# A change to a kernel

A Trainium2 kernel in Tile. Each change is traced through the code before it is run; then its result is given, and at the end why.

## The inputs

From the reference program:

~~~python
D_MODEL = 1024
BATCH = 1
SEQ = 256
DEPTH = 1
CHUNK = 64
N_PAST_CHUNKS = 8
BAND = (N_PAST_CHUNKS + 1) * CHUNK
ATT_HEADS = 8
ATT_HEAD_DIM = 64
ATT_WIDTH = ATT_HEADS * ATT_HEAD_DIM
MAX_REL = 256
N_REL = 2 * MAX_REL + 1
DN_HEADS = 4
DN_HEAD_DIM = 128
DN_WIDTH = DN_HEADS * DN_HEAD_DIM
CONV_K = 4
D_FF = 4 * D_MODEL
EPS = 1e-6
SPLITS = [ATT_WIDTH, 2 * ATT_WIDTH, 3 * ATT_WIDTH,
          3 * ATT_WIDTH + 3 * DN_WIDTH,
          3 * ATT_WIDTH + 4 * DN_WIDTH,
          3 * ATT_WIDTH + 4 * DN_WIDTH + DN_HEADS]
IN_COLS = 3 * ATT_WIDTH + 4 * DN_WIDTH + 2 * DN_HEADS
RET_HEADS = 4
RET_DK = 128
RET_DV = 256
RET_CHUNK = 128
DIFF_HEADS = 4
DIFF_DK = 128
DIFF_DV = 256
Q_BLOCK = 128
ROPE_THETA = 10000.0
N_GROUPS = 4
EXPERTS_PER_GROUP = 8
N_EXPERTS = 32
TOP_K = 2
D_EXPERT = 512
MOE_BLOCK = 128
RET_QK = 512
RET_V = 1024
DIFF_QK = 1024
DIFF_V = 1024
IN_OFFSETS = (512, 1024, 2048, 3072, 4096, 5120, 6144, 7168)
D_IN = 8192
_drawn_inputs = setup_inputs
def setup_inputs(seed=0):
    out = dict(first_inputs(seed))
    for name, value in second_inputs(seed + 1).items():
        if name != "x":
            out[name + "_2"] = value
    return out
def setup_inputs(seed=0):
    import zlib
    import numpy as np
    out = dict(_drawn_inputs(seed))
    spreads = {}
    factors = {'norm_mix_2': 4.327,
     'lam_k2_2': 7.211,
     'diff_norm_2': 8.0,
     'norm_ffn_2': 3.318,
     'b_router_group_2': 4.919,
     'b_router_expert_2': 6.381,
     'norm_final_2': 2.945}
    for name, (base, spread) in spreads.items():
        noise = np.random.default_rng([zlib.crc32(name.encode()), seed]).standard_normal(out[name].shape)
        drawn = base * np.exp(spread * noise) if base else spread * noise
        out[name] = __import__('jax').numpy.asarray(drawn.astype(out[name].dtype))
    for name, factor in factors.items():
        out[name] = (out[name] * factor).astype(out[name].dtype)
    return out
~~~

## The kernel

This version passes the check below. Parts that the changes do not touch are left out, as marked.

~~~python
import math
from contextlib import ExitStack
import numpy as np
import concourse.bass as bass
import concourse.tile as tile
from concourse import mybir
F32 = mybir.dt.float32
F32R = mybir.dt.float32r
I32 = mybir.dt.int32
AF = mybir.ActivationFunctionType
OP = mybir.AluOpType
AX = mybir.AxisListType
PSUM = bass.MemoryType.PSUM
S = 256
D = 1024
EPS = 1e-6
BIG = 1.0e4
NEG = -1.0e30
ROUND = 12582912.0
PI_LO = 3.1415925
FILL = ((0, 0, 0, 0, 0, 0, 0, 2, 2, 2), (1, 1) * 8)
NRAW = 4
CHECK = 6
TI = 1
PIECES = ((0, 512), (512, 256), (768, 256))
LAST = ((0, 512, 0, 0, 4), (0, 512, 1, 0, 4), (512, 256, 0, 0, 4), (512, 256, 1, 0, 4), (768, 256, 0, 0, 4), (768, 256, 1, 0, 2), (768, 256, 1, 2, 2))
OUTER = 4
HK = (2, 3, 4)
TCP = (1, 1)
NRAW2 = 5
NRAW2H = 3
NRAW2B = 2
def two_pi():
    full = 2 * math.pi
    out = []
    for _ in range(3):
        c = np.float32(full)
        c = float((c.view(np.int32) & np.int32(-65536)).view(np.float32))
        out.append(c)
        full -= c
    return out
TWO_PI = two_pi()
COLS = {}
NCOL = 0
for _n, _w in (("mix", 8), ("conv", 48), ("att_q_gain", 1), ("att_k_gain", 1), ("dnout", 1), ("attout", 4), ("ffn", 8), ("c", 8),
               ("nmix", 8), ("nffn", 8), ("dnorm", 2), ("nfin", 8), ("lam1", 2), ("lam2", 2), ("bada", 48)):
    COLS[_n] = NCOL
    NCOL += _w
def consts():
# ... lines 50 to 53 left out
    for l in range(7):
        s = 1 << l
        same = (i[:, None] // (2 * s)) == (i[None, :] // (2 * s))
        b.append(1.0 * (same & ((i[:, None] // s) % 2 == 1) & ((i[None, :] // s) % 2 == 0)))
    g = []
    j = np.arange(128)[:, None]
    q = np.arange(384)[None, :]
    rel = np.where(q < 256, q - j, q - 256 - j)
    for h in range(4):
        lg = math.log(1.0 - 2.0 ** (-5.0 - h))
        g.append(np.where(rel >= 0, np.exp(lg * np.maximum(rel, 0)) * 128.0 ** -0.5, 0.0))
    g.append(np.where(low, 0.0, NEG))
    inv = np.float32(10000.0) ** (-np.arange(0, 128, 2, dtype=np.float32) / np.float32(128))
    g.append(np.concatenate([inv, inv])[:, None])
    g.append(np.where(i < 64, 1.0, -1.0)[:, None])
    one = np.ones((128, 1))
    m = [one * np.arange(1, 65), one * np.arange(32, 0, -1) / 64.0, one * np.arange(4, 0, -1), 1.0 * (i[:, None] < i[None, :])]
    return [np.ascontiguousarray(np.concatenate(x, 1), dtype=np.float32) for x in (a, b, g, m)]
class Build:
    def __init__(self, ctx, tc, d, out, dbg=None, stop=99):
        self.ctx, self.tc, self.nc, self.d, self.out, self.dbg, self.stop = ctx, tc, tc.nc, d, out, dbg, stop
        self.n = 0
        self.pending = []
    def pool(self, name, bufs, space=None, ctx=None, side=None):
        kw = {"space": space} if space is not None else {}
        if side:
            kw["side"] = side
        return (ctx or self.ctx).enter_context(self.tc.tile_pool(name=name, bufs=bufs, **kw))
    def t(self, pool, shape, tag, dt=F32, bufs=None):
        self.n += 1
        kw = {"bufs": bufs} if bufs else {}
        return pool.tile(shape, dt, name=f"{tag}_{self.n}", tag=tag, **kw)
    def acc(self):
        return self.t(self.ps_a, [128, 512], "acc")
    def mis(self):
        return self.t(self.ps_m, [128, 512], "mis")
    def mis4(self):
        return self.mis().rearrange("p (h i) -> p h i", h=4)
    def dump(self, name, ap):
        if self.dbg is not None and name in self.dbg:
            self.nc.sync.dma_start(self.dbg[name], ap)
    def warm(self, n, bank=None):
        ps = (bank or self.mis)()
        for _ in range(n):
            self.nc.tensor.matmul(ps[:, 0:128], self.ones, self.ones, start=True, stop=True)
    def fill(self, n=1):
        for _ in range(n):
            while self.pending:
                try:
                    next(self.pending[0])
                    break
                except StopIteration:
                    self.pending.pop(0)
    def split(self, raw):
        nc = self.nc
        pool = self.sps[self.nsplit % len(self.sps)]
        self.nsplit += 1
        hi = self.t(pool, [128, 1024], "hi", F32R)
        lo = self.t(pool, [128, 1024], "lo", F32R)
        nc.scalar.copy(hi, raw)
        nc.vector.tensor_sub(lo, raw, hi.bitcast(F32))
        return hi, lo
    def pieces(self, W, c0, halves=(0, 1)):
        for half in halves:
            raw = self.t(self.raw, [128, 4, 512], "raw")
            self.nc.sync.dma_start(raw, W[half * 512:(half + 1) * 512, c0:c0 + 512].rearrange("(k p) c -> p k c", p=128))
            for pc in range(2):
                hi, lo = self.split(raw[:, 2 * pc:2 * pc + 2, :].rearrange("p k c -> p (k c)"))
                for kk in range(2):
                    yield half * 4 + pc * 2 + kk, hi[:, kk * 512:(kk + 1) * 512], lo[:, kk * 512:(kk + 1) * 512]
    def gemm_t(self, W, c0, xt, bank=None):
        nc = self.nc
        xh, xl = xt
        banks = [(bank or self.acc)() for _ in range(2)]
        for k, hi, lo in self.pieces(W, c0):
            for cb in range(4):
                o = banks[cb // 2][:, (cb % 2) * 256:(cb % 2 + 1) * 256]
                w = slice(cb * 128, (cb + 1) * 128)
                nc.tensor.matmul(o, hi[:, w], xh[:, k, :], start=(k == 0 and cb % 2 == 0), stop=False, skip_group_check=True)
                nc.tensor.matmul(o, hi[:, w], xl[:, k, :], start=False, stop=False, skip_group_check=True)
                nc.tensor.matmul(o, lo[:, w], xh[:, k, :], start=False, stop=(k == 7), skip_group_check=True)
        return [b.rearrange("p (c s) -> p c s", c=2) for b in banks]
    def gemm_b(self, W, c0, xt, outer=0, halves=(0, 1), bank=None, hook=None):
# ... lines 137 to 139 left out
        ps = self.pieces(W, c0, halves)
        def steps():
            n = 4 * len(halves) - outer
            for _ in range(n):
                p = next(ps)
                for t in range(2):
                    yield t, p
            rest = list(ps)
            for t in range(2):
                for i, p in enumerate(rest):
                    if t == 1 and hook:
                        hook(i, banks)
                    yield t, p
        k0, k1 = halves[0] * 4, halves[-1] * 4 + 3
        for t, (k, hi, lo) in steps():
            ts = slice(t * 128, (t + 1) * 128)
            o = banks[t]
            nc.tensor.matmul(o, xh[:, k, ts], hi, start=(k == k0), stop=False)
            nc.tensor.matmul(o, xh[:, k, ts], lo, start=False, stop=False)
            nc.tensor.matmul(o, xl[:, k, ts], hi, start=False, stop=(k == k1))
        return banks
    def rsqrt(self, pool, v, tag):
        y = self.t(pool, list(v.shape), tag + "y")
        self.nc.gpsimd.tensor_tensor(y, v, self.mhalf[:, 0:v.shape[1]], op=OP.pow)
        return y
    def rstd(self, pool, ss, scale, tag):
        v = self.t(pool, list(ss.shape), tag + "v")
        self.nc.vector.tensor_scalar(v, ss, scale, EPS, op0=OP.mult, op1=OP.add)
        return self.rsqrt(pool, v, tag)
    def sq_part(self, ss, x, t, half, n=512):
        scr = self.t(self.sm, [128, 512], "sqs", bufs=1)
        row = x[:, t, :] if len(x.shape) == 3 else x
        self.nc.scalar.activation(scr[:, 0:n], row[:, half * n:(half + 1) * n], AF.Square, accum_out=ss[:, t, half:half + 1])
    def row_rstd(self, ss):
        nc = self.nc
        v = self.t(self.sm, [128, 2], "rrs")
        nc.vector.reduce_sum(v, ss, axis=AX.X)
        return self.rstd(self.sm, v, 1.0 / D, "rr")
    def across(self, r, pool, tag):
        nc = self.nc
        ps = self.acc()
        for t in range(2):
            nc.tensor.matmul(ps[:, t * 128:(t + 1) * 128], r[:, t:t + 1].to_broadcast([128, 128]), self.ident, start=True, stop=True)
        o = self.t(pool, [128, 256], tag)
        nc.vector.tensor_copy(o, ps[:, :256])
        return o
    def xt(self):
        return (self.t(self.xtp, [128, 8, 256], "xh", F32R), self.t(self.xtp, [128, 8, 256], "xl", F32R))
    def part_T(self, src, t, k0, gains, xt, bank=None):
# ... lines 189 to 194 left out
        if gains is None:
            nc.scalar.copy(xh[:, k0:k0 + 4, ts], ps)
            nc.vector.tensor_sub(xl[:, k0:k0 + 4, ts], ps, xh[:, k0:k0 + 4, ts].bitcast(F32))
            return
        f = self.t(self.sm, [128, 4, 128], "pf")
        nc.vector.tensor_mul(f, ps, gains[:, k0:k0 + 4, None].to_broadcast([128, 4, 128]))
        nc.scalar.copy(xh[:, k0:k0 + 4, ts], f)
        nc.vector.tensor_sub(xl[:, k0:k0 + 4, ts], f, xh[:, k0:k0 + 4, ts].bitcast(F32))
    def setup(self):
        nc, d = self.nc, self.d
        T = self.t
        self.cst = self.pool("cst", 1)
        self.xp = self.pool("xp", 1)
        self.raw = self.pool("raw", NRAW)
        self.sm = self.pool("sm", 2)
        self.right = ExitStack()
        self.xtp = self.pool("xt", 2, ctx=self.right, side="right")
        self.sp = self.pool("sp", 3, ctx=self.right, side="right")
        self.adap_ctx = ExitStack()
        self.adap = self.pool("adap", 1, ctx=self.adap_ctx, side="right")
        self.ps_a = self.pool("ps_a", 4, PSUM)
        self.ps_m = self.pool("ps_m", 4, PSUM)
        x = T(self.xp, [128, 2, 1024], "x")
        nc.sync.dma_start(x[:, 0, :], d["x"][0, 0:128, :])
        ca = T(self.cst, [128, 128], "ca")
        nc.scalar.dma_start(ca, d["cst_a"])
        self.ident = ca
        nc.sync.dma_start(x[:, 1, :], d["x"][0, 128:256, :])
        cols = T(self.cst, [128, NCOL], "cols")
        nc.scalar.dma_start(cols, d["cols"])
        self.col = lambda name, i=0, n=1: cols[:, COLS[name] + i:COLS[name] + i + n]
        bc = T(self.cst, [128, 44], "bc")
        nc.scalar.dma_start(bc, d["small"].to_broadcast([128, 44]))
        self.bc = bc
        self.ones = T(self.cst, [128, 128], "ones")
        nc.vector.memset(self.ones, 1.0)
        self.mhalf = T(self.cst, [128, 32], "mhalf")
        nc.vector.memset(self.mhalf, -0.5)
        self.sc = T(self.cst, [128, 8], "sc")
        return x
    def block1(self, x, ctx):
        nc, d = self.nc, self.d
        T = self.t
        p1 = self.pool("p1", 1, ctx=ctx)
        p2 = self.pool("p2", 2, ctx=ctx)
        W = d["w_in"][0]
        mix = self.col("mix", 0, 8)
        ss = T(self.sm, [128, 2, 2], "ss")
        xt = self.xt()
        for half in range(2):
            for t in range(2):
                self.part_T(x[:, t, half * 512:(half + 1) * 512], t, 4 * half, mix, xt)
        cb = T(p1, [128, 10 * 128], "cb")
        triu, Mv, MT = cb[:, 0:128], cb[:, 128:256], cb[:, 256:384]
        lev = [cb[:, (3 + l) * 128:(4 + l) * 128] for l in range(7)]
        nexpa = T(p1, [128, 4], "nexpa")
        nc.scalar.activation(nexpa, self.bc[:, 0:4], AF.Exp)
        cw = T(p1, [128, 48], "cw")
        nc.vector.tensor_scalar(cw, self.col("conv", 0, 48), 0.5, None, op0=OP.mult)
        gqk = T(p1, [128, 1], "gqk")
        nc.vector.scalar_tensor_tensor(gqk, self.col("att_q_gain"), 64.0 ** -0.5, self.col("att_k_gain"), op0=OP.mult, op1=OP.mult)
        gc = T(p1, [128, 8], "gc")
        nc.vector.tensor_copy(gc[:, 0:4], self.col("attout", 0, 4))
        nc.vector.tensor_copy(gc[:, 4:8], self.col("dnout").to_broadcast([128, 4]))
        idb = self.ident[:, None, :].to_broadcast([128, 4, 128])
        cT = [None] * 3
        dtok = {}
        def conv(s):
            banks = self.gemm_t(W, 1536 + 512 * s, xt)
            ct = T(p1, [128, 4, 256], f"cT{s}")
            cT[s] = ct
            for b in range(2):
                pre = T(p2, [128, 2, 259], "pre")
                nc.gpsimd.memset(pre[:, :, 0:3], 0.0)
                nc.vector.tensor_mul(pre[:, :, 3:259], banks[b], rrow2)
                for i in range(2):
                    h = 2 * b + i
                    o = ct[:, h, :]
                    w = lambda j: cw[:, j * 12 + s * 4 + h:j * 12 + s * 4 + h + 1]
                    nc.scalar.mul(o, pre[:, i, 0:256], w(0))
                    for j in range(1, 4):
                        nc.vector.scalar_tensor_tensor(o, pre[:, i, j:j + 256], w(j), o, op0=OP.mult, op1=OP.add)
                y = ct[:, 2 * b:2 * b + 2, :]
                th = T(p2, [128, 2, 256], "sq")
                nc.scalar.activation(th, y, AF.Tanh)
                nc.vector.scalar_tensor_tensor(y, th, 1.0, y, op0=OP.add, op1=OP.mult)
        def l2(s):
            ssd = T(p1, [128, 2, 4], f"ssd{s}")
            for t in range(2):
                ps = self.mis4()
                for h in range(4):
                    nc.tensor.transpose(ps[:, h, :], cT[s][:, h, t * 128:(t + 1) * 128], self.ident)
                o = T(p1, [128, 4, 128], f"qk{s}{t}")
                nc.scalar.copy(o, ps)
                sq = T(p2, [128, 4, 128], "sq")
                nc.gpsimd.tensor_mul(sq, o, o)
                nc.vector.reduce_sum(ssd[:, t, :], sq, axis=AX.X)
                dtok[s, t] = o
            rdd = self.rstd(p1, ssd.rearrange("p b c -> p (b c)"), 1.0, f"ssd{s}").rearrange("p (b c) -> p b c", b=2)
            if s == 0:
                nc.vector.tensor_scalar(rdd, rdd, 128.0 ** -0.5, None, op0=OP.mult)
            for t in range(2):
                o = dtok[s, t]
                nc.gpsimd.tensor_mul(o, o, rdd[:, t, :, None].to_broadcast([128, 4, 128]))
                ps = self.mis4()
                for h in range(4):
                    nc.tensor.transpose(ps[:, h, :], o[:, h, :], self.ident)
                nc.scalar.copy(cT[s][:, :, t * 128:(t + 1) * 128], ps)
        def ab_load():
            rawab = T(self.raw, [128, 8, 128], "raw")
            nc.sync.dma_start(rawab, W[:, 3464:3592].rearrange("(k p) c -> p k c", p=128))
            return self.split(rawab.rearrange("p k c -> p (k c)"))
        def ab_gemm(hi, lo):
            pab = self.mis()
            for k in range(8):
                w = slice(k * 128, (k + 1) * 128)
                nc.tensor.matmul(pab[:, :256], hi[:, w], xt[0][:, k, :], start=(k == 0), stop=False)
                nc.tensor.matmul(pab[:, :256], hi[:, w], xt[1][:, k, :], start=False, stop=False)
                nc.tensor.matmul(pab[:, :256], lo[:, w], xt[0][:, k, :], start=False, stop=(k == 7))
            abT = T(p1, [128, 256], "abT")
            nc.vector.tensor_mul(abT, pab[:, :256], rrow)
            pab = self.mis()
            for t in range(2):
                nc.tensor.transpose(pab[:, t * 128:(t + 1) * 128], abT[:, t * 128:(t + 1) * 128], self.ident)
            ab = T(p1, [128, 2, 8], "ab")
            nc.vector.tensor_copy(ab, pab[:, :256].rearrange("p (t c) -> p t c", t=2)[:, :, 120:128])
            return ab
        g = T(p1, [128, 2, 4], "g")
        beta = T(p1, [128, 2, 4], "beta")
        def decay_gates(ab):
            z = T(p1, [128, 2, 4], "z")
            nc.vector.tensor_add(z, ab[:, :, 0:4], self.bc[:, None, 4:8].to_broadcast([128, 2, 4]))
            az = T(p1, [128, 2, 4], "az")
            nc.vector.scalar_tensor_tensor(az, z, -1.0, z, op0=OP.mult, op1=OP.min)
            nc.vector.tensor_scalar(beta, ab[:, :, 4:8], -85.0, None, op0=OP.max)
            nc.scalar.activation(beta, beta, AF.Exp, scale=-1.0)
            nc.scalar.activation(az, az, AF.Exp)
            nc.scalar.activation(az, az, AF.Ln, bias=1.0)
            nc.vector.scalar_tensor_tensor(z, z, 0.0, az, op0=OP.max, op1=OP.add)
            nc.vector.scalar_tensor_tensor(g, z, -1.0, nexpa[:, None, :].to_broadcast([128, 2, 4]), op0=OP.mult, op1=OP.mult)
            nc.vector.tensor_scalar(beta, beta, 1.0, None, op0=OP.add)
            nc.vector.reciprocal(beta, beta)
            self.dump("g", g)
            self.dump("beta", beta)
        U, Dm, A, attT, vb = [], [], [], [], [None, None]
        kt = T(p1, [128, 4, 128], "kt")
        qd = T(p1, [128, 4, 128], "qd")
        be = T(p1, [128, 4], "be")
        kf = T(p1, [128, 4], "kf")
        Lt = []
        def decays(t):
            psd = self.mis()
            nc.tensor.matmul(psd[:, 0:4], triu, g[:, t, :], start=True, stop=True)
            dec = T(p2, [128, 4], "dec")
            nc.vector.tensor_copy(dec, psd[:, 0:4])
            R = self.mis4()
            for h in range(4):
                nc.tensor.matmul(R[:, h, :], g[:, t, h:h + 1].to_broadcast([128, 128]), triu, start=True, stop=True)
            L = T(p2, [128, 4, 128], "L")
            LT = T(p2, [128, 4, 128], "LT")
            for h in range(4):
                nc.vector.scalar_tensor_tensor(L[:, h, :], R[:, h, :], dec[:, h:h + 1], Mv, op0=OP.subtract, op1=OP.max)
            nc.scalar.activation(L, L, AF.Exp, scale=-1.0)
            for h in range(4):
                nc.vector.scalar_tensor_tensor(LT[:, h, :], R[:, h, :], dec[:, h:h + 1], MT, op0=OP.subtract, op1=OP.min)
            nc.scalar.activation(LT, LT, AF.Exp)
            if t == 0:
                nc.vector.tensor_sub(kf, R[:, :, 127], dec)
                nc.scalar.activation(kf, kf, AF.Exp)
            else:
                nc.scalar.activation(qd, R, AF.Exp)
                nc.scalar.activation(be, dec, AF.Exp)
                nc.vector.tensor_mul(be, be, beta[:, t, :])
            Lt.append((L, LT))
        def gram(t):
            L, kT = Lt[t][0], cT[1]
            ts = slice(t * 128, (t + 1) * 128)
            kk = self.mis4()
            for h in range(4):
                nc.tensor.matmul(kk[:, h, :], kT[:, h, ts], kT[:, h, ts], start=True, stop=True)
            for h in range(4):
                nc.vector.scalar_tensor_tensor(L[:, h, :], kk[:, h, :], beta[:, t, h:h + 1], L[:, h, :], op0=OP.mult, op1=OP.mult)
            A.append(L)
        def intra(t):
            LT, qT, kT = Lt[t][1], cT[0], cT[1]
            ts = slice(t * 128, (t + 1) * 128)
            if t == 0:
                nc.gpsimd.tensor_mul(kt, dtok[1, 0], kf[:, :, None].to_broadcast([128, 4, 128]))
            else:
                nc.gpsimd.tensor_mul(qd, qd, qT[:, :, 128:256])
            kq = self.mis4()
            for h in range(4):
                nc.tensor.matmul(kq[:, h, :], kT[:, h, ts], qT[:, h, ts], start=True, stop=True)
            nc.vector.tensor_mul(LT, kq, LT)
            attT.append(LT)
        def values(t):
            pv = self.mis4()
            for h in range(4):
                nc.tensor.transpose(pv[:, h, :], cT[2][:, h, t * 128:(t + 1) * 128], self.ident)
            v = T(p2, [128, 4, 128], "vb")
            nc.vector.tensor_mul(v, pv, beta[:, t, :, None].to_broadcast([128, 4, 128]))
            vb[t] = v
        def level(l, t):
            B = T(p2, [128, 4, 128], "B")
            nc.gpsimd.tensor_mul(B, A[t], lev[l][:, None, :].to_broadcast([128, 4, 128]))
            w = self.mis4()
            if l == 0:
                U.append(T(p2, [128, 4, 128], "U"))
                Dm.append(T(p2, [128, 4, 128], "D"))
                for h in range(4):
                    nc.tensor.transpose(w[:, h, :], B[:, h, :], self.ident)
                nc.vector.tensor_sub(U[t], idb, w)
                nc.gpsimd.tensor_sub(Dm[t], idb, B)
                return
            for h in range(4):
                nc.tensor.matmul(w[:, h, :], B[:, h, :], U[t][:, h, :], start=True, stop=True)
            Ws = T(p2, [128, 4, 128], "Ws")
            nc.scalar.copy(Ws, w)
            u = self.mis4()
            for h in range(4):
                nc.tensor.matmul(u[:, h, :], Dm[t][:, h, :], Ws[:, h, :], start=True, stop=True)
            if l < 6:
                dd = self.mis4()
                for h in range(4):
                    nc.tensor.matmul(dd[:, h, :], Ws[:, h, :], Dm[t][:, h, :], start=True, stop=True)
            nc.vector.tensor_sub(U[t], U[t], u)
            if l < 6:
                nc.vector.tensor_sub(Dm[t], Dm[t], dd)
        def mm4(lhs, rhs):
            o = self.mis4()
            for h in range(4):
                nc.tensor.matmul(o[:, h, :], lhs[:, h, :], rhs[:, h, :], start=True, stop=True)
            return o
        sd = T(p1, [128, 2, 4], "sd")
        odn = []
        def scan():
            vn = T(p2, [128, 4, 128], "D")
            nc.scalar.copy(vn, mm4(U[0], vb[0]))
            s1 = T(p1, [128, 4, 128], "s1")
            nc.scalar.copy(s1, mm4(kt, vn))
            rr = T(p2, [128, 4, 128], "Ws")
            nc.vector.tensor_mul(rr, mm4(cT[1][:, :, 128:256], s1), be[:, :, None].to_broadcast([128, 4, 128]))
            nc.gpsimd.tensor_sub(rr, vb[1], rr)
            vn1 = T(p2, [128, 4, 128], "D")
            nc.scalar.copy(vn1, mm4(U[1], rr))
            for t in range(2):
                if t == 0:
                    o = mm4(attT[0], vn)
                else:
                    o = self.mis4()
                    for h in range(4):
                        nc.tensor.matmul(o[:, h, :], qd[:, h, :], s1[:, h, :], start=True, stop=False)
                        nc.tensor.matmul(o[:, h, :], attT[1][:, h, :], vn1[:, h, :], start=False, stop=True)
                os = T(p2, [128, 4, 128], "B")
                nc.scalar.copy(os, o)
                scr = T(p2, [128, 4, 128], "Ws")
                nc.gpsimd.tensor_mul(scr, os, os)
                nc.vector.reduce_sum(sd[:, t, :], scr, axis=AX.X)
                odn.append(os)
        tok = {}
        sqk = T(p1, [128, 2, 2, 8], "sqk")
        def qk_gemm(i):
            banks = self.gemm_b(W, 512 * i, xt)
            for t in range(2):
                o = T(p1, [128, 8, 64], f"qk{i}{t}")
                nc.scalar.mul(o, banks[t].rearrange("p (h c) -> p h c", h=8), r[:, t:t + 1])
                sq = T(p2, [128, 8, 64], "sq")
                nc.gpsimd.tensor_mul(sq, o, o)
                nc.vector.reduce_sum(sqk[:, i, t, :], sq, axis=AX.X)
                tok[i, t] = o
        aT = [None, None]
        def qk_norm():
            rqk = self.rstd(p1, sqk.rearrange("p a b c -> p (a b c)"), 1.0 / 64, "sqk").rearrange("p (a b c) -> p a b c", a=2, b=2)
            for i in range(2):
                o = T(p1, [128, 4, 256], f"aT{i}")
                for t in range(2):
                    nc.gpsimd.tensor_mul(tok[i, t], tok[i, t], rqk[:, i, t, :, None].to_broadcast([128, 8, 64]))
                    ps = self.mis4()
                    f = tok[i, t].rearrange("p h c -> p (h c)")
                    for pr in range(4):
                        nc.tensor.transpose(ps[:, pr, :], f[:, pr * 128:(pr + 1) * 128], self.ident)
                    if i == 0:
                        nc.scalar.copy(o[:, :, t * 128:(t + 1) * 128], ps)
                    else:
                        nc.scalar.mul(o[:, :, t * 128:(t + 1) * 128], ps, gqk)
                aT[i] = o
        v = [T(p1, [128, 512], f"v{t}") for t in range(2)]
        def v_gemm():
            banks = self.gemm_b(W, 1024, xt)
            for t in range(2):
                nc.scalar.mul(v[t], banks[t], r[:, t:t + 1])
# ... lines 486 to 488 left out
        def head(h):
            if h == 0:
                oa.extend(T(p1, [128, 512], f"qk0{t}") for t in range(2))
            if h % 2 == 0:
                bias2[0] = T(p2, [128, 2, 256], "bias")
                nc.scalar.dma_start(bias2[0], d["rel_rows"][h:h + 2].rearrange("h p c -> p h c"))
                nc.gpsimd.memset(bias2[0][0:64, :, 192:256], NEG)
            bias = bias2[0][:, h % 2, :]
            pr, r0 = h // 2, 64 * (h % 2)
            sc = self.mis()
            s = T(p2, [128, 384], "pre")
            mx = T(p2, [128, 2], "mx")
            for t in range(2):
# ... lines 502 to 532 left out
        def att_rms():
            so = T(p1, [128, 2], "so")
            for t in range(2):
                scr = T(p2, [128, 512], "sq")
                nc.scalar.activation(scr, oa[t], AF.Square, accum_out=so[:, t:t + 1])
                self.dump(f"oa{t}", oa[t])
            return self.rstd(p1, so, 1.0 / 512, "so")
        gt = []
        def gate_gemm():
            banks = self.gemm_b(W, 3072, xt)
            for t in range(2):
                o = T(p1, [128, 512], f"gt{t}")
                nc.scalar.activation(o, banks[t], AF.Tanh, scale=rh[:, t:t + 1])
                nc.vector.scalar_tensor_tensor(o, o, 1.0, banks[t], op0=OP.add, op1=OP.mult)
                gt.append(o)
        def dn_out():
            rd = self.rstd(p1, sd.rearrange("p a b -> p (a b)"), 1.0 / 128, "sd").rearrange("p (a b) -> p a b", a=2)
            for t in range(2):
                o = odn[t]
                nc.gpsimd.tensor_mul(o, o, rd[:, t, :, None].to_broadcast([128, 4, 128]))
                o = o.rearrange("p h c -> p (h c)")
                nc.vector.scalar_tensor_tensor(o, o, rh[:, t:t + 1], gt[t], op0=OP.mult, op1=OP.mult)
                odn[t] = o
                self.dump(f"on{t}", o)
        ab = ab_load()
        for half in range(2):
            for t in range(2):
                self.sq_part(ss, x, t, half)
        r = self.row_rstd(ss)
        rrow = self.across(r, p1, "rrow")
        rrow2 = rrow[:, None, :].to_broadcast([128, 2, 256])
        rh = T(p1, [128, 2], "rh")
        nc.vector.tensor_scalar(rh, r, 0.5, None, op0=OP.mult)
        ab = ab_gemm(*ab)
        self.modulation()
        conv(1)
        nc.sync.dma_start(cb, d["cst_b"])
        decay_gates(ab)
        for t in range(2):
            decays(t)
        l2(1)
        for t in range(2):
            gram(t)
        for l in range(7):
            for t in range(2):
                level(l, t)
            self.fill(FILL[0][l])
        conv(0)
        l2(0)
        for t in range(2):
            intra(t)
        self.dump("qT", cT[0])
        self.dump("kT", cT[1])
        qk_gemm(0)
        self.fill(FILL[0][7])
        qk_gemm(1)
        self.fill(FILL[0][8])
        conv(2)
        self.dump("vT", cT[2])
        values(0)
        values(1)
        self.fill(FILL[0][9])
        v_gemm()
        scan()
        qk_norm()
        ct = self.xt()
        for h in range(8):
            head(h)
        gate_gemm()
        dn_out()
        for t in range(2):
            self.part_T(odn[t], t, 4, gc, ct, self.acc)
        out = [self.gemm_b(d["w_out"][0], half * 512, ct, halves=(1,)) for half in range(2)]
        ra = att_rms()
        ss = T(self.sm, [128, 2, 2], "ss")
        zt = self.xt()
        for half in range(2):
            hs = slice(half * 512, (half + 1) * 512)
            for t in range(2):
                nc.vector.tensor_add(x[:, t, hs], x[:, t, hs], out[half][t])
            banks = self.gemm_b(d["w_out"][0], half * 512, ct, outer=(half == 1), halves=(0,), bank=self.mis)
            for t in range(2):
                nc.vector.scalar_tensor_tensor(x[:, t, hs], banks[t], ra[:, t:t + 1], x[:, t, hs], op0=OP.mult, op1=OP.add)
                self.part_T(x[:, t, hs], t, 4 * half, self.col("ffn", 0, 8), zt, self.acc)
# ... lines 617 to 619 left out
    def ffn(self, x, zt, ss, ctx):
        nc, d = self.nc, self.d
        T = self.t
        p2 = self.pool("f2", 2, ctx=ctx)
        W2 = d["w_ff2"][0]
        r = self.row_rstd(ss)
        r2 = T(self.sm, [128, 2], "r2")
        nc.vector.tensor_mul(r2, r, r)
        accs = [self.acc() for _ in range(4)]
        def up(s):
            banks = self.gemm_t(d["w_ff1"][0], 512 * s, zt, bank=self.mis)
            self.fill(FILL[1][2 * s])
            zh = T(p2, [128, 2, 512], "zh", F32R)
            zl = T(p2, [128, 2, 512], "zl", F32R)
            for b in range(2):
                ps = banks[b].rearrange("p c s -> p (c s)")
                z = T(p2, [128, 512], "z")
                nc.scalar.activation(z, ps, AF.Relu)
                nc.gpsimd.tensor_mul(z, z, z)
                nc.scalar.copy(zh[:, b, :], z)
                nc.vector.tensor_sub(zl[:, b, :], z, zh[:, b, :].bitcast(F32))
            return zh, zl
        nxt = up(0)
        for s in range(8):
            zh, zl = nxt
            if s < 7:
                nxt = up(s + 1)
            pcs = []
            for half in range(2):
                raw = T(self.raw, [128, 2, 1024], "raw")
                r0 = 512 * s + 256 * half
                nc.sync.dma_start(raw, W2[r0:r0 + 256, :].rearrange("(k p) c -> p k c", p=128))
                for kk in range(2):
                    pcs.append((half * 2 + kk, raw[:, kk, :]))
            self.fill(FILL[1][2 * s + 1])
            if s < 7:
                steps = [(k, raw, [(t, c) for t in range(2) for c in range(2)]) for k, raw in pcs]
                steps = ((k, self.split(raw), tc) for k, raw, tc in steps)
            else:
                sp = [self.split(raw) for _, raw in pcs]
                steps = [(k, sp[k], [(t, c)]) for c in range(2) for t in range(2) for k in range(4)]
            for k, (hi, lo), tcs in steps:
                for t, c in tcs:
                    o = (k % 2) * 256 + t * 128
                    zs, ls = zh[:, k // 2, o:o + 128], zl[:, k // 2, o:o + 128]
                    cs = slice(c * 512, (c + 1) * 512)
                    a = accs[t * 2 + c]
                    nc.tensor.matmul(a, zs, hi[:, cs], start=(s == 0 and k == 0), stop=False)
                    nc.tensor.matmul(a, zs, lo[:, cs], start=False, stop=False)
                    nc.tensor.matmul(a, ls, hi[:, cs], start=False, stop=(s == 7 and k == 3))
        ss = T(self.sm, [128, 2, 2], "ss")
        for c in range(2):
            cs = slice(c * 512, (c + 1) * 512)
            for t in range(2):
                nc.vector.scalar_tensor_tensor(x[:, t, cs], accs[t * 2 + c], r2[:, t:t + 1], x[:, t, cs], op0=OP.mult, op1=OP.add)
                self.sq_part(ss, x, t, c)
        self.dump("x2", x)
        return ss
    def raw_T(self, x):
        banks = []
        for kp in range(4):
            ps = self.mis().rearrange("p (k s) -> p k s", k=2)
            for t in range(2):
                for kk in range(2):
                    k = 2 * kp + kk
                    self.nc.tensor.transpose(ps[:, kk, t * 128:(t + 1) * 128], x[:, t, k * 128:(k + 1) * 128], self.ident)
            banks.append(ps)
        return banks
# ... lines 688 to 706 left out
    def rows(self, cols, o):
        nc = self.nc
        for half in range(2):
            ps = self.acc()
            for k in range(4):
                j = half * 4 + k
                nc.tensor.matmul(ps[:, k * 128:(k + 1) * 128], cols[:, j:j + 1].to_broadcast([128, 128]), self.ident, start=True, stop=True)
            nc.scalar.copy(o[:, half * 512:(half + 1) * 512], ps)
        return o
    def modulation(self):
        nc = self.nc
        th = self.t(self.cst, [128, 8], "scth")
        nc.scalar.activation(th, self.col("c", 0, 8), AF.Tanh, scale=0.5)
        nc.vector.scalar_tensor_tensor(self.sc, th, 1.0, self.col("c", 0, 8), op0=OP.add, op1=OP.mult)
        nc.vector.tensor_scalar(self.sc, self.sc, 0.5, None, op0=OP.mult)
        self.mod = [self.t(self.cst, [128, 8], f"mod{i}") for i in range(6)]
        self.pending = [self.ada(i) for i in range(6)]
    def scale_of(self, gain, sc, tag):
        o = self.t(self.cst, [128, 8], tag)
        self.nc.vector.scalar_tensor_tensor(o, sc, 1.0, gain, op0=OP.add, op1=OP.mult)
        return o
    def block2(self, x, ss, inner, outer):
        nc, d = self.nc, self.d
        T = self.t
# ... lines 731 to 734 left out
        W = d["w_in_2"][0]
# ... lines 736 to 780 left out
        def roped(c0, o):
            banks = self.gemm_t(W, c0, xt)
            for b in range(2):
                bank = banks[b]
                m2 = T(p2, [128, 2, 256], "m2")
                m1 = T(p2, [128, 2, 256], "m1")
                nc.vector.tensor_mul(m2[64:128], bank[0:64], sin[0:64, None, :].to_broadcast([64, 2, 256]))
                nc.vector.tensor_mul(m2[0:64], bank[64:128], sin[64:128, None, :].to_broadcast([64, 2, 256]))
                nc.vector.tensor_mul(m1, bank, cos[:, None, :].to_broadcast([128, 2, 256]))
                nc.gpsimd.tensor_add(o[:, 2 * b:2 * b + 2, :], m1, m2)
            return o
        def tokens(c0, n, tag):
            o = [T(p1, [128, 512 * n], f"{tag}{t}") for t in range(2)]
            for s in range(n):
                banks = self.gemm_b(W, c0 + 512 * s, xt)
                for t in range(2):
                    nc.scalar.copy(o[t][:, s * 512:(s + 1) * 512], banks[t])
            return o
# ... lines 799 to 895 left out
        def gates(c0, tag):
            o = T(q1, [128, 8, 256], tag)
            for s in range(2):
                banks = self.gemm_t(W, c0 + 512 * s, xt)
                for b in range(2):
                    nc.scalar.activation(o[:, 4 * s + 2 * b:4 * s + 2 * b + 2, :], banks[b], AF.Tanh, scale=0.5)
            return o
# ... lines 903 to 933 left out
        def update(t, s, b, banks):
            c = slice(s * 512 + b * 256, s * 512 + (b + 1) * 256)
            m = T(self.sm, [128, 512], "pf")[:, 0:256]
            nc.vector.tensor_mul(m, banks[t][:, b * 256:(b + 1) * 256], self.g1[:, c])
            nc.vector.tensor_add(x[:, t, c], x[:, t, c], m)
            self.sq_part(ss, x, t, 2 * s + b, 256)
        def turn(t, s, b):
            k0 = 4 * s + 2 * b
            ps = self.mis4()
            for k in range(2):
                nc.tensor.transpose(ps[:, k, :], x[:, t, (k0 + k) * 128:(k0 + k + 1) * 128], self.ident)
            if TCP[t]:
                nc.scalar.copy(zT[:, k0:k0 + 2, t * 128:(t + 1) * 128], ps[:, 0:2, :])
            else:
                nc.vector.tensor_copy(zT[:, k0:k0 + 2, t * 128:(t + 1) * 128], ps[:, 0:2, :])
        def logits(t, s):
            for k in range(4 * s, 4 * s + 4):
                nc.tensor.matmul(pl[t][:, 0:36], zT[:, k, t * 128:(t + 1) * 128], self.wr[:, k, :], start=(k == 0), stop=(k == 7))
        def first(i, banks):
            if i == 0:
                for b in range(2):
                    update(0, 1, b, banks)
            if i in HK[0:2]:
                turn(0, 1, HK.index(i))
            if i == HK[2]:
                logits(0, 1)
# ... lines 960 to 988 left out
    def moe_setup(self):
        nc, d = self.nc, self.d
        T = self.t
# ... lines 992 to 1011 left out
    def choose(self, t):
        nc = self.nc
        T = self.t
# ... lines 1015 to 1035 left out
    def route(self):
        nc = self.nc
        T = self.t
        p1 = self.m0
        M = self.M
        pp = self.mis()
        nc.tensor.matmul(pp[:, 0:32], self.striu, M[:, 0, :], start=True, stop=True)
        nc.tensor.matmul(pp[:, 32:64], self.ones, M[:, 0, :], start=True, stop=False)
        nc.tensor.matmul(pp[:, 32:64], self.striu, M[:, 1, :], start=False, stop=True)
        P = self.P = T(p1, [128, 2, 32], "P")
        nc.vector.scalar_tensor_tensor(P, pp[:, 0:64].rearrange("p (t e) -> p t e", t=2), 1.0, M, op0=OP.add, op1=OP.mult)
    def weights(self):
        nc = self.nc
        T = self.t
# ... lines 1050 to 1083 left out
    def moe(self, x, ctx):
        nc, d = self.nc, self.d
        T = self.t
# ... lines 1087 to 1096 left out
            def slot():
                nonlocal n
                tiles = [T(pool, [128, w], tag) for pool, tag, w in slots[n % len(slots)]]
                n += 1
                return tiles if len(tiles) == 2 else [tiles[0][:, 0:1024], tiles[0][:, 1024:2048], tiles[0]]
            def put(sl, c):
                f = c.shape[1] // 2
                if len(sl) == 3:
                    nc.sync.dma_start(sl[2].rearrange("p (f c) -> p f c", f=2 * f), c)
                else:
                    for h in range(2):
                        nc.sync.dma_start(sl[h].rearrange("p (f c) -> p f c", f=f), c[:, h * f:(h + 1) * f, :])
# ... lines 1109 to 1137 left out
        def load():
            return ahead.pop(0) if ahead else next(loads)
# ... lines 1140 to 1166 left out
        def slots_T(j, G):
            pg = self.mis()
            pw = self.mis()
            for t in range(2):
                nc.tensor.transpose(pg[:, t * 128:(t + 1) * 128], G[t].bitcast(F32), self.ident)
                nc.tensor.matmul(pw[:, 0:2], G[t].bitcast(F32), self.Wm[:, t, 2 * j:2 * j + 2], start=(t == 0), stop=(t == 1))
            GT = T(p2, [128, 256], "GT", F32R)
            nc.scalar.copy(GT, pg[:, :256])
            ws = T(p2, [128, 1], "ws")
            nc.vector.tensor_copy(ws[0:64], pw[0:64, 0:1])
            nc.vector.tensor_copy(ws[64:128], pw[64:128, 1:2])
            return GT, ws
# ... lines 1179 to 1187 left out
            def up():
                o = self.acc()
                for i, half, raw in [(i, half, load()) for i in range(2) for half in range(2)]:
                    for kk in range(4):
                        k = half * 4 + kk
                        nc.tensor.matmul(o[i * 64:(i + 1) * 64, :], xg[:, k, i * 64:(i + 1) * 64], raw[kk // 2][:, kk % 2 * 512:(kk % 2 + 1) * 512],
                                         start=(k == 0), stop=(k == 7))
                return o
# ... lines 1196 to 1280 left out
    def piece(self, q, c0, n, py, GT, yacc, fs, nf, g2, yf):
        nc = self.nc
        T = self.t
# ... lines 1284 to 1303 left out
    def overflow(self, p1, p2, x, yacc):
        nc, d, tc = self.nc, self.d, self.tc
        T = self.t
        P, Wm, cnt, r3, a2, sh2, iota = self.P, self.Wm, self.cnt, self.r3, self.a2, self.sh2, self.iota
        most = nc.values_load(cnt[0:1, 32:33], min_val=0, max_val=256)
        with tc.If(most > 64):
            with tc.For_i(0, 32, 1) as e:
                n = nc.values_load(cnt[0:1, bass.ds(e, 1)], min_val=0, max_val=256)
                with tc.If(n > 64):
# ... lines 1313 to 1317 left out
                    def part(name, k):
                        src = d[name][0, bass.ds(e, 1)]
                        src = src.rearrange("o (p f) c -> p (o f) c", f=4) if name == "w_exp_down_2" else src.rearrange("o (k p) c -> p (o k) c", p=128)
                        w = T(self.sm, [128, 512], "sqs", bufs=1)
                        if name == "w_exp_down_2":
                            nc.gpsimd.dma_start(w, src[:, k // 2, (k % 2) * 512:(k % 2 + 1) * 512])
                        else:
                            nc.gpsimd.dma_start(w, src[:, k, :])
                        return w
                    for b in range(1, 4):
                        G, Gr = [], []
                        for t in range(2):
# ... lines 1330 to 1332 left out
                            nc.vector.tensor_scalar(o, iota, sh, None, op0=OP.is_equal)
                            G.append(o)
                            o = T(p2, [128, 64], f"Gr{t}", bufs=1)
                            nc.vector.tensor_scalar(o, G[t].bitcast(F32), r3[:, t:t + 1], None, op0=OP.mult)
                            Gr.append(o)
                        pw = self.mis()
                        pg = self.mis()
# ... lines 1340 to 1343 left out
                        GT = T(p2, [64, 256], "GT", F32)
# ... lines 1345 to 1354 left out
                        for name in ("w_exp_gate_2", "w_exp_up_2"):
                            o = self.acc()
                            for k in range(8):
                                nc.tensor.matmul(o[0:64, :], xg[:, k, :], part(name, k), start=(k == 0), stop=(k == 7))
                            pr.append(o)
                        th = T(self.sm, [64, 512], "pf")
                        nc.scalar.activation(th, pr[0][0:64, :], AF.Tanh, scale=0.5)
                        nc.vector.scalar_tensor_tensor(th, th, 1.0, pr[0][0:64, :], op0=OP.add, op1=OP.mult)
                        nc.vector.scalar_tensor_tensor(th, th, ws, pr[1][0:64, :], op0=OP.mult, op1=OP.mult)
                        pt = self.mis()
                        for f in range(4):
                            nc.tensor.transpose(pt[:, f * 64:(f + 1) * 64], th[:, f:512:4], self.ident[0:64, 0:64])
                        hT = T(self.sm, [128, 512], "pf")[:, 0:256]
                        nc.scalar.copy(hT, pt[:, 0:256])
                        hT = hT.rearrange("p (f s) -> p f s", f=4)
                        for c in range(2):
                            ccs = slice(c * 512, (c + 1) * 512)
                            py = self.acc()
                            for f in range(4):
                                nc.tensor.matmul(py[0:64, :], hT[:, f, :], part("w_exp_down_2", 2 * f + c), start=(f == 0), stop=(f == 3))
                            y = T(self.sm, [64, 512], "pf")
                            nc.vector.tensor_copy(y, py[0:64, :])
                            for t in range(2):
                                pc = self.mis()
                                nc.tensor.matmul(pc, GT[:, t * 128:(t + 1) * 128], y, start=True, stop=True)
                                nc.vector.tensor_add(yacc[t][:, ccs], yacc[t][:, ccs], pc)
    def run(self):
        x = self.setup()
        self.sps, self.nsplit = [self.sp] * 3, 0
        with ExitStack() as c:
            zt, ss = self.block1(x, c)
        if self.stop <= 1:
            self.adap_ctx.close()
            return self.right.close()
        dense = ExitStack()
        self.sps, self.nsplit = [self.sp] * 3 + [self.pool("sp1", 1, ctx=dense, side="right")], 0
        with ExitStack() as c:
            ss = self.ffn(x, zt, ss, c)
        if self.stop <= 2:
            dense.close()
            self.adap_ctx.close()
            return self.right.close()
        dense.close()
        self.sps, self.nsplit = [self.sp] * 3 + [self.pool("sp1", 1, ctx=dense, side="right")], 0
        self.block2(x, ss, ExitStack(), dense)
        dense.close()
        self.adap_ctx.close()
        if self.stop > 3:
            with ExitStack() as c:
                self.moe(x, c)
        self.right.close()
def layout(inputs):
    a = {k: np.ascontiguousarray(v) for k, v in inputs.items()}
    rr = a.pop("rel_bias")
    win = np.lib.stride_tricks.sliding_window_view(rr[0, :, ::-1], 256, axis=1)
    a["rel_rows"] = np.ascontiguousarray(win[:, 1:129][:, ::-1])
# ... lines 1411 to 1423 left out
def build(tc, d, out, dbg=None, stop=99):
    with ExitStack() as ctx:
        Build(ctx, tc, d, out, dbg, stop).run()
def kernel(**inputs):
    import concourse.bacc as bacc
    from concourse.bass_utils import run_bass_kernel_spmd
    nc = bacc.Bacc("TRN2", target_bir_lowering=False, num_devices=1)
    arrays = {f"in_{n}": a for n, a in layout(inputs).items()}
    d = {n[3:]: nc.dram_tensor(n, a.shape, mybir.dt.from_np(a.dtype), kind="ExternalInput").ap() for n, a in arrays.items()}
    out = nc.dram_tensor("out_0_dram", (1, S, D), F32, kind="ExternalOutput").ap()
    with tile.TileContext(nc) as tc:
        build(tc, d, out)
    return run_bass_kernel_spmd(nc, [arrays], core_ids=[0]).results[0]["out_0_dram"]
~~~

## The check

Each version is built for the chip and then run in the instruction-level simulator with its race detector on. The run must end, and the outputs must be finite and agree with the reference within bounds. A version can fail by a data race, a semaphore race, a deadlock, NaN or inf, wrong values, a read of memory that it has not written, or a refusal by the build. The simulator fills memory that was never written with NaN and refuses most reads of bytes that still belong to an earlier tile. Tile gives a tile its slot at its first write; tiles of one tag take their slots in the order in which the code first writes them, while other ready work may be reordered; a deadlock over slots is found when the kernel is built.

## Change 1, to the kernel above

~~~diff
--- before.py
+++ after.py
@@ -21,6 +21,9 @@
 FILL = ((0, 0, 0, 0, 0, 0, 0, 2, 2, 2), (1, 1) * 8)
 NRAW = 4
 CHECK = 6
+ORDER = (6,) * 11
+TAPS = ((1, 0),)
+POOL = (1, 8, 21, 29, 30, 31, 33, 35, 37, 42)
 TI = 1
 PIECES = ((0, 512), (512, 256), (768, 256))
 LAST = ((0, 512, 0, 0, 4), (0, 512, 1, 0, 4), (512, 256, 0, 0, 4), (512, 256, 1, 0, 4), (768, 256, 0, 0, 4), (768, 256, 1, 0, 2), (768, 256, 1, 2, 2))
@@ -111,7 +114,8 @@
         hi = self.t(pool, [128, 1024], "hi", F32R)
         lo = self.t(pool, [128, 1024], "lo", F32R)
         nc.scalar.copy(hi, raw)
-        nc.vector.tensor_sub(lo, raw, hi.bitcast(F32))
+        (nc.gpsimd if self.total in POOL else nc.vector).tensor_sub(lo, raw, hi.bitcast(F32))
+        self.total += 1
         return hi, lo
     def pieces(self, W, c0, halves=(0, 1)):
         for half in halves:
@@ -273,7 +277,7 @@
                     w = lambda j: cw[:, j * 12 + s * 4 + h:j * 12 + s * 4 + h + 1]
                     nc.scalar.mul(o, pre[:, i, 0:256], w(0))
                     for j in range(1, 4):
-                        nc.vector.scalar_tensor_tensor(o, pre[:, i, j:j + 256], w(j), o, op0=OP.mult, op1=OP.add)
+                        (nc.gpsimd if (s, h) in TAPS else nc.vector).scalar_tensor_tensor(o, pre[:, i, j:j + 256], w(j), o, op0=OP.mult, op1=OP.add)
                 y = ct[:, 2 * b:2 * b + 2, :]
                 th = T(p2, [128, 2, 256], "sq")
                 nc.scalar.activation(th, y, AF.Tanh)
@@ -573,26 +577,21 @@
         l2(1)
         for t in range(2):
             gram(t)
+        todo = [lambda: conv(0), lambda: l2(0), lambda: [intra(t) for t in range(2)], lambda: qk_gemm(0), lambda: self.fill(FILL[0][7]),
+                lambda: qk_gemm(1), lambda: self.fill(FILL[0][8]), lambda: conv(2), lambda: [values(t) for t in range(2)],
+                lambda: self.fill(FILL[0][9]), v_gemm]
+        def steps(l):
+            for i, a in enumerate(ORDER):
+                if a == l:
+                    todo[i]()
         for l in range(7):
             for t in range(2):
                 level(l, t)
             self.fill(FILL[0][l])
-        conv(0)
-        l2(0)
-        for t in range(2):
-            intra(t)
+            steps(l)
         self.dump("qT", cT[0])
         self.dump("kT", cT[1])
-        qk_gemm(0)
-        self.fill(FILL[0][7])
-        qk_gemm(1)
-        self.fill(FILL[0][8])
-        conv(2)
         self.dump("vT", cT[2])
-        values(0)
-        values(1)
-        self.fill(FILL[0][9])
-        v_gemm()
         scan()
         qk_norm()
         ct = self.xt()
@@ -1380,7 +1379,7 @@
                                 nc.vector.tensor_add(yacc[t][:, ccs], yacc[t][:, ccs], pc)
     def run(self):
         x = self.setup()
-        self.sps, self.nsplit = [self.sp] * 3, 0
+        self.sps, self.nsplit, self.total = [self.sp] * 3, 0, 0
         with ExitStack() as c:
             zt, ss = self.block1(x, c)
         if self.stop <= 1:
~~~

### Trace

1. The hunks in order.
 - Constants: `ORDER` (eleven 6s), `TAPS = ((1, 0),)` and `POOL` (ten indices, 1 to 42). They touch no buffer.
 - `split`: the subtraction into `lo` (tag "lo", pools `sp` and `sp1`, F32R [128, 1024]) goes to GpSimd when `self.total` is in `POOL`, and a counter is added.
 - `conv`: the three tap instructions for s=1, h=0 go to GpSimd. They touch `pre` (tag "pre"), `cw` and `ct`.
 - `block1`: eleven calls move into the list `todo`, called by `steps(l)`. Two dumps now come later in the code.
 - `run`: `self.total` starts at 0.

2. Is the counter set before its first read? `x = self.setup()` comes first, and `setup` is printed from its first line to `return x` with no call of `split`. The next line sets `self.sps, self.nsplit, self.total = [self.sp] * 3, 0, 0`. The first `split` is then `ab_load()` in `block1`. The later resets write only `self.sps` and `self.nsplit`, so `total` keeps counting through the feed-forward part and `block2`. That is a Python number at build time, so nothing at run time depends on it.

3. Which splits move? `ab_load` takes total 0, on Vector. `conv(1)` calls `gemm_t`, whose `pieces` does two halves times two `pc`, so four splits: total 1 (Pool), 2, 3, 4 (Vector). The later indices 8, 21, 29, 30, 31, 33, 35, 37 and 42 fall wherever the count stands. `ada` is left out, and whether it splits cannot be read, so the exact owners stay unknown. What matters is whether every possible call of `split` has operands that GpSimd can reach.

4. Are the split operands legal for GpSimd? The Trainium skill's PSUM page says that GpSimd cannot touch PSUM. In `pieces` the input is `raw[:, 2 * pc:2 * pc + 2, :]` from `self.raw`, an SBUF pool. In `ab_load` it is `rawab` from the same pool, and in `ffn` it is `raw[:, kk, :]`, also SBUF. `hi` and `lo` come from `self.sps`, whose pools `sp` and `sp1` are opened with no `space`, hence SBUF. The shapes agree: two rows of 512 make 1024, and eight of 128 make 1024. All start at partition 0.

5. Does the output type matter? `lo` is F32R and `hi.bitcast(F32)` is read as fp32, exactly as on Vector. The operation is a plain two-input subtract, and GpSimd already runs `nc.gpsimd.tensor_sub(Dm[t], idb, B)`. A GpSimd write into an F32R tile is not in the printed lines before the change, and the Trainium skill does not say that such a write is barred. The matmul consumes the same declared dtype, written through a tile of that dtype, so the numbers keep hi plus lo equal to raw to the same precision. A small residual risk with the builder remains.

6. Is the read of `hi` ordered? `nc.scalar.copy(hi, raw)` runs on ScalarE and the subtraction now on Pool. Tile records the read after write on `hi` and emits the semaphore. The matmuls that read `lo` wait on Pool instead of Vector by the same tracking. The next user of a "lo" slot waits for those matmuls. `raw` is released only after both the copy and the subtract. No wait in this path was written by hand, so none went missing with the engine.

7. Could Pool's strict order make a cycle? The Pool queue in the early part holds the `pre` memsets, the moved subtraction and the taps. Take total 1: it waits for the raw DMA and the `hi` copy, neither of which needs Pool. The memset of `pre` needs only a free "pre" slot. The tap j=1 needs `nc.scalar.mul(o, pre[:, i, 0:256], w(0))`, which needs `pre` filled from `banks[b]`, hence the split of total 1, which precedes it in program order. No new tile is allocated, and the order of first writes per tag is unchanged: `hi` is still written first by ScalarE, and `lo` still one per split. Every dependency points backward in the code, which leaves no loop for the slots.

8. The taps: for s=1, the pair (1, 0) needs h=0, so b=0, i=0. `o` is `ct[:, 0, :]`, [128, 256] in SBUF (`p1`). `pre` is SBUF (`p2`), with inputs `pre[:, 0, 1:257]`, `2:258` and `3:259`; the last ends at 259, the tile's width. `w(j)` is column j*12+4, so 16, 28 and 40, inside the 48 of `cw`, written by `nc.vector.tensor_scalar(cw, ...)` before `conv`. Nothing here is in PSUM; `banks[b]` is read by the unmoved Vector multiply.

9. Do the three taps race with each other on Pool? The Trainium skill's GPSIMD page warns that consecutive Pool instructions are no barrier between cores when one reads partitions that another core wrote. Tap 2 reads `o` on the same partitions that tap 1 wrote, each core in its own 16. Tile also tracks the read after write. The later Tanh by ScalarE over `y = ct[:, 0:2, :]` waits for both Pool (h=0) and Vector (h=1). In-place `o` as second input and output has the same address per element, so no element is read after its own overwrite.

10. Is `scalar_tensor_tensor` available on GpSimd with a pointer scalar? The printed Pool instructions are `tensor_tensor`, `tensor_mul`, `tensor_add`, `tensor_sub`, `memset` and DMAs. The Trainium skill does not say that this form is refused there. The operators are mult and add in fp32. This is the one operand form without a printed precedent, and it stays as a refusal risk not shown by any line.

11. The moved block: does `steps(l)` reproduce the order? `todo` holds conv(0), l2(0), intra for both t, qk_gemm(0), fill 7, qk_gemm(1), fill 8, conv(2), values for both t, fill 9, v_gemm: eleven, matching `(6,) * 11`. At l=0 and l=3 no entry matches. At l=6, after `level(6, 0)`, `level(6, 1)` and `self.fill(FILL[0][6])` with 0 rounds, all eleven run in index order. Then `scan()` follows. That is the old sequence exactly.

12. Names in the closures: `steps` here is local to `block1`, and the `steps` in `gemm_b` and `ffn` are local to theirs. `lambda: [intra(t) for t in range(2)]` binds its own t. `v_gemm` is defined above the list. `cT[0]`, `attT`, `vb` and `tok` fill in the same order before `scan` and `qk_norm` read them. The dumps of `qT`, `kT` and `vT` do nothing, since `dbg` is None.

13. Weighing. The reorder is an identity, the counter is set in time, and both engine moves keep operands in SBUF with Tile's own ordering. The riskiest new access is Pool's three-tap chain on `ct[:, 0, :]`, closed by `pre = T(p2, [128, 2, 259], "pre")` and `ct = T(p1, [128, 4, 256], ...)` being SBUF tiles on shared partitions under Tile's tracking. What remains is a refusal of the Pool form or of the F32R write, neither shown by a line. The forecast is a pass.

Verdict before the run: it passes the check (chance of passing: 87 in 100).

### Result

The version was refused by the build.

~~~text
ValueError: I-354: Engine Pool is invalid for TensorScalarPtr instruction. Must be DVE. A scalar_tensor_tensor runs only on the Vector engine (DVE), and the compiler refuses the program. Use nc.vector.scalar_tensor_tensor
  line 1425, in build: Build(ctx, tc, d, out, dbg, stop).run()
  line 1384, in run: zt, ss = self.block1(x, c)
  line 572, in block1: conv(1)
  line 280, in conv: (nc.gpsimd if (s, h) in TAPS else nc.vector).scalar_tensor_tensor(o, pre[:, i, j:j + 256], w(j), o, op0=OP.mult, op1=OP.add)
~~~

## Trying a fix

The build refuses `scalar_tensor_tensor` on Pool: message I-354 gives Vector as its only engine. Line 572 calls `conv(1)`, and line 280 picks `nc.gpsimd` because `TAPS = ((1, 0),)` matches s=1, h=0. The first refused call is therefore j=1 of the changed tap line. Step 10 left this form open as a risk; its operands are legal, the instruction is not. A repair can keep the three taps on Pool with instructions it accepts: a two-tensor multiply by the broadcast column `w(j)`, then an add into `o`. Pool already runs both kinds, the multiply with a broadcast operand in `l2`. The product needs its own tile, since the windows of `pre` overlap. The moved `split` subtraction is a two-tensor form, and no other printed Pool line has the slip.

~~~diff
--- before.py
+++ after.py
@@ -278,5 +278,10 @@
                     nc.scalar.mul(o, pre[:, i, 0:256], w(0))
                     for j in range(1, 4):
-                        (nc.gpsimd if (s, h) in TAPS else nc.vector).scalar_tensor_tensor(o, pre[:, i, j:j + 256], w(j), o, op0=OP.mult, op1=OP.add)
+                        if (s, h) in TAPS:
+                            tap = T(p2, [128, 256], "sq")
+                            nc.gpsimd.tensor_mul(tap, pre[:, i, j:j + 256], w(j).to_broadcast([128, 256]))
+                            nc.gpsimd.tensor_add(o, o, tap)
+                        else:
+                            nc.vector.scalar_tensor_tensor(o, pre[:, i, j:j + 256], w(j), o, op0=OP.mult, op1=OP.add)
                 y = ct[:, 2 * b:2 * b + 2, :]
                 th = T(p2, [128, 2, 256], "sq")
~~~

The Pool branch now issues only two-tensor instructions, so the refusal goes. The product takes 1 KiB in tag `sq`, whose slots already hold 2 KiB per partition, so the space total stays. Each product is consumed by the next add, before `th` needs a slot, which gives no cycle. The risks are a refusal of Pool's F32R write in `split` that the first error hid, and a small rounding difference. Both weigh less than the evidence for a pass. Chance of passing: 88 in 100.

The patched version passed the check.

The patched version passes, though it was not run on a chip. The patch cures the fault for the check: all three taps stay on Pool as a multiply and an add, and nothing of the change is undone. It gives up the one-instruction form and takes three turns of the `sq` slots. The pass also covers Pool's F32R write in `split`, which the forecast left open. No run tested the reorder or `POOL` alone.

## Why change 1 failed

The deciding rule is that an engine has to offer the instruction form itself; legal memory, shapes and dtype do not make up for a missing form. It comes from the build's message. Before the change, the tap line and every other printed `scalar_tensor_tensor` were called on `nc.vector`, so the rule was never met. The refusal comes when the instruction is built, before any wait or slot is at issue.

On a chip. The build refuses this version, so no program exists and nothing reaches a chip.

The trace in hindsight. Step 10 went wrong. It reached the right question, "Is `scalar_tensor_tensor` available on GpSimd with a pointer scalar?", found no printed precedent, and left it as a refusal risk. Step 13 carried that on to a forecast of a pass. The assumption was that a form legal on Vector is legal on Pool unless a page bars it. The printed kernel gave a hint and no proof: each `scalar_tensor_tensor` in it is called on `nc.vector`, and no printed line multiplies by a pointer scalar on Pool.

Step 10's list of Pool forms is right, and the patch is built from two of them. Steps 8 and 9 checked bounds, memory and core ordering of an instruction that cannot be built. Step 5's doubt about an F32R write by GpSimd is settled for the check, since the patched version keeps those writes and passes. The reorder count in step 11 is sound: eleven entries, all at l=6.

Three smaller slips did not matter to the result. Step 1 counts two dumps that come later, but three do: `qT`, `kT` and `vT`. Step 7's list of early Pool work leaves out the `pow` in `rsqrt`, on which `rrow2` and so the filling of `pre` depend; it stands earlier in the code, so it adds no cycle. Step 3 says that the owners of all the later indices stay unknown, but index 8 can be read: `FILL[0]` is 0 for all seven levels, so no `fill` runs a round before `conv(0)`, whose four splits are 5 to 8.

To carry over. When a change moves an instruction from `nc.vector` to `nc.gpsimd`, check that the instruction form itself exists on Pool, apart from its memory and shapes; `scalar_tensor_tensor` is Vector only.
